# A change to a kernel

A Trainium2 kernel in raw Bass. Each change is traced through the code before it is run; then its result is given, and at the end why.

## The inputs

From the reference program:

~~~python
D_MODEL = 1024
BATCH = 1
SEQ = 512
DEPTH = 1
DEC_BATCH = 8
DEC_SEQ = 1
PAST_LEN = 4096
PAGE_SIZE = 128
N_META = 16
MLA_HEADS = 8
Q_LORA = 384
KV_LORA = 256
NOPE_DIM = 64
ROPE_DIM = 32
V_DIM = 64
ROPE_THETA = 10000.0
Q_BLOCK = 128
RET_HEADS = 4
RET_DK = 128
RET_DV = 128
RET_CHUNK = 128
D_FF = 2816
CONV_W = 3
LN_EPS = 1e-5
RMS_EPS = 1e-6
ALPHA = (2 * DEPTH) ** 0.25
BETA = (8 * DEPTH) ** -0.25
IN_SIZES = (Q_LORA, KV_LORA, ROPE_DIM, RET_HEADS * RET_DK, RET_HEADS * RET_DK, RET_HEADS * RET_DV, RET_HEADS * RET_DV, D_MODEL, D_MODEL)
N_IN = Q_LORA + KV_LORA + ROPE_DIM + 2 * RET_HEADS * RET_DK + 2 * RET_HEADS * RET_DV + 2 * D_MODEL
kernel_name = 'mla_retention_convffn_hybrid_step'
~~~

The reference program's inputs, by name, type and shape:

~~~text
x_prompt: float32 [1, 512, 1024]
x_sample: float32 [8, 1, 1024]
cache_kv_latent: float32 [1, 320, 128, 256]
cache_k_rope: float32 [1, 320, 128, 32]
state_retention: float32 [1, 8, 4, 128, 128]
state_ffn_conv: float32 [1, 8, 2, 2816]
page_table: int32 [8, 32]
meta_tokens: float32 [16, 1024]
ln0_g: float32 [1024]
ln0_b: float32 [1024]
w_in: float32 [1, 1024, 4768]
q_norm_g: float32 [1, 384]
kv_norm_g: float32 [1, 256]
w_uq: float32 [1, 384, 8, 96]
w_uk: float32 [1, 256, 8, 64]
w_uv: float32 [1, 256, 8, 64]
ret_gn_g: float32 [1, 512]
w_attn_out: float32 [1, 512, 1024]
w_ret_out: float32 [1, 512, 1024]
w_o: float32 [1, 1024, 1024]
ln1_g: float32 [1, 1024]
ln1_b: float32 [1, 1024]
w_ffn_in: float32 [1, 1024, 5632]
conv_w: float32 [1, 3, 2816]
conv_b: float32 [1, 2816]
w_ffn_out: float32 [1, 2816, 1024]
ln2_g: float32 [1, 1024]
ln2_b: float32 [1, 1024]
~~~

## The kernel

This version passes the check below. Parts that the changes do not touch are left out, as marked.

~~~python
from contextlib import ExitStack, contextmanager
import numpy as np
import concourse.bass as bass
from concourse import mybir
ALU = mybir.AluOpType
ACT = mybir.ActivationFunctionType
F32 = mybir.dt.float32
F32R = mybir.dt.float32r
I32 = mybir.dt.int32
AX = mybir.AxisListType.X
P = 128
D = 1024
KT = D // P
SEQ, META, DEC = 512, 16, 8
COLS = DEC + META + SEQ
HALF = COLS // 2
T0 = DEC + META
NT = 5
# ... lines 19 to 22 left out
DFF = 2816
FT = DFF // P
# ... lines 25 to 36 left out
def tile_cols(t):
    return (0, T0) if t == 0 else (T0 + P * (t - 1), P)
# ... lines 39 to 83 left out
class Count:
    def __init__(self, sem, step=1, start=0):
        self.sem, self.step, self.n, self.term, self.inside = sem, step, start, 0, False
    def add(self, k=1):
        assert not k or not Count.looping or self.inside, f"not declared in the loop: {self.sem}"
        self.n += k
    def after(self, k=1):
        self.add(k)
        assert self.n > 0, f"a wait against zero: {self.sem}"
        return self.term + self.n * self.step
    looping = False
# ... lines 95 to 100 left out
        Count.looping = True
        yield i
        Count.looping = False
# ... lines 104 to 108 left out
def build(nc, ins, outs):
    ctx = ExitStack()
    with ctx:
        consts = {k: nc.inline_tensor(v, name=k + "_const") for k, v in shape_constants().items()}
# ... lines 113 to 123 left out
        XH = fixed("x_hi", [P, KT, COLS], F32R)
        XL = fixed("x_lo", [P, KT, COLS], F32R)
# ... lines 126 to 132 left out
        SQ = fixed("square_consts", [P, 5, P])
        SMALL = fixed("small_consts", [P, 66])
        VT = fixed("vectors_T", [P, 9])
        CV = fixed("conv_T", [P, 88])
        PV = fixed("conv_prev_T", [P, FT, 2 * DEC])
# ... lines 138 to 140 left out
        EPS = fixed("eps", [P, 2])
        STAT = fixed("stats", [P, NT, 2, 6])
        MV = fixed("mean_var", [P, NT, 2])
        SDV = fixed("std", [P, NT])
        RSV = fixed("rstd", [P, NT])
# ... lines 146 to 156 left out
            return nc.alloc_sbuf_tensor_at(name, shape, dt, offset=base + arena + off)
        def plan(start, *items):
            got, off = [], start
            for name, shape, *dt in items:
                got.append(at(name, off, shape, *dt))
# ... lines 162 to 170 stand in the diff
            ("rk", [P, COLS]), ("rv", [P, COLS]), ("rg", [P, COLS]), ("rot_swap", [P, COLS]),
            ("rot_tmp", [P, COLS]), ("rq_dec", [P, 4, P]), ("k_dec", [P, NT, P]), ("v_tok", [P, NT, P]),
            ("k_tok0", [P, P]), ("v_blocks", [P, DEC, P]), ("inner", [P, 4, P]), ("inner0", [P, T0]),
            ("states", [P, NT, P]), ("state_s", [P, DEC, P]), ("o_T", [P, COLS]), ("o_cent", [P, COLS]),
            ("o_sq", [P, COLS]), ("o_rstd", [P, COLS]))
        (CTOK, QN, CNT, MR, KRT, KRO, UQ, UK, TQ, QT, KTB, VB, UKT, SG), e2 = plan(
# ... lines 177 to 181 left out
        (QSQ, RIN), _ = plan(e2, ("lat_sq", [P, 3, COLS]), ("lat_rms", [P, COLS]))
        (EX, SD, PTS), e3 = plan(e2, ("probs", [P, 2, 528]), ("diag", [P, 2, P]), ("probs_T", [P, 2, NT, P]))
        (PGC,), _ = plan(0, ("pages_c", [P, 2, NPAGES, KVL]))
        (CTX, QAB, UV), _ = plan(e3, ("c_tok0", [T0, KVL]), ("q_abs", [P, 2, DEC, HEADS]), ("w_uv", [P, 2, 512]))
        assert PGC.shape[2] * KVL * 4 == 32768
        (PGR, SCB, PB, QRB, SSM, OL, SPART, OPART, QNW, QRW), e4 = plan(
# ... lines 188 to 203 left out
        XS = at("x_sum_T", 84000, [P, KT, COLS])
# ... lines 205 to 214 left out
        PS = ctx.enter_context(nc.psum_tensor("PS", [P, 8, 512], F32))
        def pair(p, lo=0, hi=P):
# ... lines 217 to 219 left out
        def head_space(hh, lo, n, rows=P):
# ... lines 221 to 223 left out
        xT_scr = nc.dram_tensor("x_T_scratch", (P, KT, COLS), F32, kind="Internal").ap()
        g_scr = nc.dram_tensor("gate_scratch", (2, KT, P, COLS), F32, kind="Internal").ap()
        s_free = [sem(f"psum_free{p}") for p in range(4)]
        s_fa = [sem(f"psum_full_for_act{p}") for p in range(4)]
        s_fd = [sem(f"psum_full_for_dve{p}") for p in range(4)]
        s_act, s_dve, s_pool = sem("act_own_order"), sem("dve_own_order"), sem("pool_own_order")
        s_win = [sem(f"weights_landed{j}") for j in range(2)]
        s_whi, s_wsplit, s_done = sem("weights_hi"), sem("weights_split"), sem("slot_done")
        s_x = [sem(f"x_landed{t}") for t in range(NT)]
        names = ("consts_landed consts2_landed vectors_T_ready stats_ready std_ready x_gained x_scaled "
                 "x_normed ln_turned x_hi_ready x_split x_tok_stored swap_ready k_feat q_feat g_ready "
                 "head_done sn_ready state_landed state_stored inner_ready tok_ready ot_ready sq_ready "
                 "sd_ready final_state_stored lat_sq lat_sd lat_normed tok_out_ready out_stored "
                 "head_w_landed proj_done q_heads_ready uk_T_ready scores_full nmax_ready exp_ready "
                 "probs_ready probs_turned probs_back attn_done gate_full gate_stored0 gate_stored1 "
                 "kr_landed idx_in gate_free0 gate_free1 idx_ready rope_pages0 rope_pages1 rope_turned "
                 "rope_back chunk_turned odd_turned ct_act ct_dve pair_scored q_staged parts_back "
# ... lines 241 to 247 stand in the diff
            sem(n)
        s_pg = [[sem(f"pages_landed{j}_{c}") for c in range(NCH)] for j in range(2)]
        S = sems
        w_in = ins["w_in"][0].rearrange("(k p) n -> p k n", p=P)
        w_ffi = ins["w_ffn_in"][0].rearrange("(k p) n -> p k n", p=P)
        w_ffo = ins["w_ffn_out"][0].rearrange("(k p) n -> p k n", p=P)
        w_ao = ins["w_attn_out"][0].rearrange("(k p) n -> p k n", p=P)
        w_ro = ins["w_ret_out"][0].rearrange("(k p) n -> p k n", p=P)
        w_o = ins["w_o"][0].rearrange("(k p) n -> p k n", p=P)
        w_uq = ins["w_uq"][0].rearrange("(k p) h n -> p k h n", p=P)
        w_uk = ins["w_uk"][0].rearrange("(k p) h n -> p k (h n)", p=P)
        w_uv = ins["w_uv"][0].rearrange("(k p) h n -> p k (h n)", p=P)
# ... lines 260 to 270 left out
        COL_A, COL_B = slice(0, T0 + 2 * P), slice(T0 + 2 * P, COLS)
# ... lines 272 to 276 left out
        def evac_cols(t):
            c0, r = tile_cols(t)
            return slice(c0, c0 + r), r
# ... lines 280 to 283 left out
        def _(sp):
# ... lines 285 to 288 left out
            def slot(par, parts, first=False):
                if not first:
                    sp.wait_ge(raw_free.sem, raw_free.after())
                for dst, src in parts:
                    sp.dma_start(dst, src).then_inc(s_win[par], 16)
            def cols_slot(n, w, c0, c1, nk=8, k0=0, first=False):
                par = buf(n)
                slot(par, [(RAW[:, par, 0:nk, 0:P], w[:, k0:k0 + nk, bass.ds(c0, P)]),
# ... lines 297 to 319 stand in the diff
            sp.dma_start(HC[:], consts["ret_head"].ap()).then_inc(c2, 16)
            sp.dma_start(SMALL[:], consts["small"].ap()).then_inc(c2, 16)
            sp.dma_start(CN[:].rearrange("p a b -> p (a b)"),
                         ins["state_ffn_conv"][0].rearrange("b j f -> (b j) f")).then_inc(c2, 16)
            for q in range(4):
                sp.dma_start(PTI[q:P:4, :], ins["page_table"].rearrange("b j -> j b"),
                             allow_slow_non_contiguous=True).then_inc(c2, 16)
            st_dram = ins["state_retention"][0].rearrange("b h k v -> k b h v")
# ... lines 328 to 331 left out
            def state_store(h):
                sp.wait_ge(inner.sem, inner.after())
                sp.dma_start(outs[4][0, 0, bass.ds(h, 1)].rearrange("h k v -> k (h v)"), RS[:, NT - 1, :]
                             ).then_inc(S["final_state_stored"], 16)
                sp.wait_ge(sn.sem, sn.after())
                sp.dma_start(sto_dram[:, :, bass.ds(h, 1), :].rearrange("k b h v -> k b (h v)"), ST[:]
# ... lines 338 to 344 stand in the diff
                cols_slot(0, w_in, i * P + (OFF_RK + P), i * P + (OFF_RV + P))
                cols_slot(1, w_in, i * P + (OFF_RQ + P), i * P + (OFF_RG + P))
                state_store(i)
                sp.wait_ge(ot.sem, ot.after())
# ... lines 349 to 361 left out
            sp.dma_start(MR[64:P, :], consts["mla_rope"].ap()).then_inc(S["idx_in"], 16)
            sp.dma_start(UV[:], w_uv).then_inc(S["idx_in"], 16)
            def head_weights(p):
                hw = S["head_w_landed"]
                for hh in range(2):
                    src = w_uq[:, :, bass.ds(p * 2 + hh, 1), :].rearrange("p k h n -> p k (h n)")
                    sp.dma_start(UQ[:, :, hh, 0:QD_], src[:, :, 0:QD_]).then_inc(hw, 16)
                    sp.dma_start(UQ[:, :, hh, QD_:QD_ + 16], src[:, :, QD_ - 16:QD_]).then_inc(hw, 16)
                    sp.dma_start(UQ[:, :, hh, QD_ + 16:P], src[:, :, NOPE:NOPE + 16]).then_inc(hw, 16)
# ... lines 371 to 373 left out
            def store(dst, src):
                sp.dma_start(dst, src).then_inc(S["out_stored"], 16)
# ... lines 376 to 408 left out
            sp.wait_ge(s_done, N_MERGE + 6)
# ... lines 410 to 413 left out
            for j, name in enumerate(("ln1_g", "ln1_b")):
                sp.dma_start(GB1[:, j, :], ins[name][0].partition_broadcast(P)).then_inc(S["gb_landed"], 16)
# ... lines 416 to 420 left out
            for part, nf in enumerate(FFN_TILES):
# ... lines 422 to 430 left out
                if part == 0:
                    sp.wait_ge(S["x_normed"], 2 * NT)
                    for j, name in enumerate(("ln2_g", "ln2_b")):
                        sp.dma_start(GB2[:, j, :], ins[name][0].partition_broadcast(P)).then_inc(S["gb_landed"], 16)
# ... lines 435 to 439 left out
            for b in range(DEC):
                k, r = divmod(b, 4)
                store(outs[9][0, b, 1].rearrange("(f p) -> f p", p=P), CST[r:4 * FT:4, 1 + k, :])
            y_out = Count(S["x_normed"], start=2 * NT)
# ... lines 444 to 451 left out
        def _(pool):
            chain = Count(S["pool_own_order"])
            turned = Count(S["ln_turned"])
            scaled, gb = Count(S["x_scaled"]), Count(S["gb_landed"], 16)
            def norm_end(x, t, bias):
                r = tile_cols(t)[1]
# ... lines 458 to 469 stand in the diff
                nc.gpsimd.tensor_copy(
                    IDB[:, par, :], IDX[:, bass.ds(b, 1), :].rearrange("p b c -> p (b c)")).then_inc(chain.sem, 1)
                pool.wait_ge(chain.sem, chain.after())
            def chunk(par, c):
# ... lines 474 to 497 left out
            with loop(pool, 3, {chain: 2, s_full: 2, weighed: 2 * NCH}) as i:
                for par in range(2):
                    pool.wait_ge(s_full.sem, s_full.after())
                    rows_of(par, i * 2 + (2 + par))
                    pool.sem_inc(S["go_on"])
                    rope_page(par)
                    for c in range(NCH):
                        pool.wait_ge(weighed.sem, weighed.after())
                        pool.sem_inc(S["go_on"])
                        chunk(par, c)
            pool.wait_ge(gb.sem, gb.after(4))
            for t in range(NT):
                norm_end(YK, t, GB2)
        @block.scalar
        def _(act):
            chain = Count(S["act_own_order"])
            landed = [Count(s_win[j], 16) for j in range(2)]
            reuse = Count(s_done)
            done = Count(s_done)
            fa = [Count(s_fa[p]) for p in range(4)]
            def hi(n, nk=8, first=False):
                par = buf(n)
                act.wait_ge(landed[par].sem, landed[par].after(2))
# ... lines 521 to 528 stand in the diff
                nc.scalar.activation(SDV[0:r, t:t + 1], MV[0:r, t, 1:2], ACT.Sqrt, bias=EPS[0:r, 0:1]
                                     ).then_inc(S["std_ready"], 1)
# ... lines 531 to 554 stand in the diff
                    ins_ = nc.scalar.activation(two(SW[lo:lo + 64, :]), pair(0, 64 - lo, 128 - lo), ACT.Copy,
                                                scale=scale)
                ins_.then_inc(S["swap_ready"], 1)
            def centred():
                act.wait_ge(fa[2].sem, fa[2].after())
                nc.scalar.activation(two(OC[:]), pair(2), ACT.Copy)
                nc.scalar.activation(two(OSQ[:]), pair(2), ACT.Square).then_inc(S["sq_ready"], 1)
            def deviation():
                act.wait_ge(fa[3].sem, fa[3].after())
                nc.scalar.activation(two(ORS[:]), pair(3), ACT.Sqrt, bias=EPS[:, 0:1]).then_inc(S["sd_ready"], 1)
            def ret_head(prev, n_next):
                if prev:
                    hi(1)
                act.wait_ge(fa[0].sem, fa[0].after())
                if prev:
# ... lines 570 to 572 left out
                nc.scalar.activation(two(RV[:]), pair(1), ACT.Copy).then_inc(s_free[1], 1)
# ... lines 574 to 598 left out
            nc.scalar.activation(two(QN[:, 0, :]), pair(0), ACT.Copy).then_inc(s_free[0], 1)
            act.wait_ge(done.sem, done.after())
            nc.scalar.activation(two(QN[:, 1, :]), pair(1), ACT.Copy).then_inc(s_free[1], 1)
            act.wait_ge(fa[0].sem, fa[0].after())
            nc.scalar.activation(two(QN[:, 2, :]), pair(0), ACT.Copy).then_inc(chain.sem, 1)
# ... lines 604 to 612 left out
            nc.scalar.activation(two(CNT[:, 0, :]), pair(0), ACT.Copy).then_inc(s_free[0], 1)
            act.wait_ge(done.sem, done.after())
            nc.scalar.activation(two(CNT[:, 1, :]), pair(1), ACT.Copy).then_inc(chain.sem, 1)
# ... lines 616 to 624 left out
            act.sem_inc(S["gate_stored0"], 16)
            act.sem_inc(S["gate_stored1"], 16)
# ... lines 627 to 696 left out
            def exp_sample(par):
                act.wait_ge(shifted.sem, shifted.after())
                nc.scalar.activation(PB[:, par, 0:33], SCB[:, par], ACT.Exp, scale=SCALE).then_inc(S["exp_s"], 1)
            def parts_back(a):
                act.wait_ge(scored.sem, scored.after())
                nc.scalar.activation(SPART[:, a, :], PS[:, 4 + a, :], ACT.Copy).then_inc(S["parts_back"], 1)
            def rope_back(par, half, bank):
                act.wait_ge(rope_t.sem, rope_t.after())
                nc.scalar.activation(RTT[:, par, 4 * half:4 * half + 4, :].rearrange("p c s -> p (c s)"),
                                     PS[:, bank, :], ACT.Copy).then_inc(S["rope_back"], 1)
            def ret_hi():
                act.wait_ge(S["pv_chunk"], (DEC - 2) * NCH + 5)
                nc.scalar.activation(BH[:], BT[:], ACT.Copy).then_inc(S["ab_hi"], 1)
# ... lines 710 to 734 left out
            hi(N_MERGE + 2, 4)
            act.wait_ge(S["a_done"], 1)
            nc.scalar.activation(AH[:], AT[:], ACT.Copy).then_inc(S["ab_hi"], 1)
            hi(N_MERGE + 3, 4)
            m_added = Count(S["m_added"])
            def merged_hi(jj):
                act.wait_ge(m_added.sem, m_added.after())
                nc.scalar.activation(MH[:, 2 * jj:2 * jj + 2, :], GWA[:], ACT.Copy, scale=0.5).then_inc(S["m_hi"], 1)
            hi(N_MERGE + 4, 4)
            merged_hi(0)
            hi(N_MERGE + 5, 4)
            merged_hi(1)
            hi(N_MERGE + 6, 4)
            hi(N_MERGE + 7, 4)
            hi(N_O)
# ... lines 750 to 760 stand in the diff
                for j in range(2):
                    last = nc.scalar.activation(XH[:, 4 * j:4 * j + 4, cols], PS[:, 5 + 2 * j, :].rearrange(
                        "p (k c) -> p k c", c=P)[:, :, 0:r], ACT.Copy)
                last.then_inc(S["x_hi_ready"], 1)
            def hi_behind(n, tiles):
                act.wait_ge(S["o_full"], tiles)
                reuse.add(-1)
                hi(n)
            hi_behind(N_O + 2, 2)
            hi_behind(N_O + 3, 4)
            deviation_of(0)
            hi_behind(N_OB, 10)
            deviation_of(1)
            row_hi(0)
            hi_behind(N_OB + 1, 12)
            deviation_of(2)
# ... lines 777 to 787 left out
            def conv_start(m, f):
# ... lines 789 to 793 left out
                nc.scalar.activation(AB[:, m, 2 + HALF - DEC:], PS[:, 2 * m + 1, 0:HALF], ACT.Copy).then_inc(chain.sem, 1)
# ... lines 795 to 797 left out
                nc.scalar.activation(css(f), PS[:, 2 * m, 0:DEC].rearrange("p (k r) -> p k r", k=2),
                                     ACT.Copy).then_inc(s_free[m], 1)
                act.wait_ge(chain.sem, chain.after(0))
                nc.scalar.activation(ACC[:, m, DEC:], AB[:, m, 0:META + SEQ], ACT.Identity,
                                     scale=CV[:, bass.ds(f, 1)], bias=CV[:, bass.ds(f + 3 * FT, 1)])
# ... lines 803 to 805 left out
            for part, nf in enumerate(FFN_TILES):
                f0 = sum(FFN_TILES[:part])
                def ffn_in_pair(i, next_a, next_b):
# ... lines 809 to 814 left out
                    for m in range(2):
                        act.wait_ge(h_ready.sem, h_ready.after())
                        nc.scalar.activation(FH[:, bass.ds(i * 2 + m, 1), :].rearrange("p a c -> p (a c)"), HF[:, m],
                                             ACT.Copy).then_inc(S["h_hi"], 1)
# ... lines 819 to 828 left out
                def out_cols(jj, hi_a, hi_b):
                    act.wait_ge(done.sem, done.after())
                    hi_a()
                    if not last:
                        act.wait_ge(fa[0].sem, fa[0].after())
                        nc.scalar.activation(two(TT[:, bass.ds(jj * 2, 1), :].rearrange("p a c -> p (a c)")), pair(0),
                                             ACT.Copy).then_inc(s_free[0], 1)
                    act.wait_ge(done.sem, done.after())
                    if not last:
                        nc.scalar.activation(two(TT[:, bass.ds(jj * 2 + 1, 1), :].rearrange("p a c -> p (a c)")),
                                             pair(1), ACT.Copy).then_inc(s_free[1], 1)
# ... lines 840 to 852 left out
        def _(dve):
            chain = Count(S["dve_own_order"])
            whi = Count(s_whi)
            fd = [Count(s_fd[p]) for p in range(4)]
            done = Count(s_done)
            V = nc.vector
            def lo(n, nk=8):
                par = buf(n)
                dve.wait_ge(whi.sem, whi.after())
                V.tensor_tensor(WL[:, par, 0:nk], RAW[:, par, 0:nk], WH[:, par, 0:nk].bitcast(F32), ALU.subtract
                                ).then_inc(s_wsplit, 1)
            def lo_quarter(n, q):
                par, k = buf(n), slice(2 * q, 2 * q + 2)
                if q == 0:
                    dve.wait_ge(whi.sem, whi.after())
                last = V.tensor_tensor(WL[:, par, k], RAW[:, par, k], WH[:, par, k].bitcast(F32), ALU.subtract)
                if q == 3:
                    last.then_inc(s_wsplit, 1)
            std, x_hi = Count(S["std_ready"]), Count(S["x_hi_ready"])
            def norm_begin(x, t, gain):
                r = tile_cols(t)[1]
                for j in range(2):
                    V.bn_stats(STAT[0:r, t, j, :], x[0:r, t, 512 * j:512 * j + 512]).then_inc(chain.sem, 1)
                    chain.add()
                dve.wait_ge(chain.sem, chain.after(0))
                V.bn_aggr(MV[0:r, t, :], STAT[0:r, t, :, :].rearrange("p a b -> p (a b)")).then_inc(S["stats_ready"], 1)
                dve.wait_ge(stats.sem, stats.after())
                V.scalar_tensor_tensor(x[0:r, t, :], x[0:r, t, :], MV[0:r, t, 0:1], gain[0:r, 0, :], ALU.subtract,
                                       ALU.mult).then_inc(chain.sem, 1)
# ... lines 882 to 916 stand in the diff
            c2 = Count(S["consts2_landed"], 16)
            dve.wait_ge(c2.sem, c2.after(8))
            def rotate(dst, scale, s_out):
                dve.wait_ge(swap_ready.sem, swap_ready.after())
                V.tensor_tensor(TP[:], SW[:], RR[:, 1, :], ALU.mult)
                V.scalar_tensor_tensor(two(dst), pair(0), scale, two(RR[:, 0, :]), ALU.mult, ALU.mult).then_inc(chain.sem, 1)
                dve.wait_ge(chain.sem, chain.after())
                V.tensor_tensor(dst, dst, TP[:], ALU.add).then_inc(s_out, 1)
# ... lines 925 to 927 left out
            def outputs_back(h):
                dve.wait_ge(fd[3].sem, fd[3].after())
                V.tensor_copy(OT[:, DEC:T0], PS[:, 7, DEC:T0])
                V.tensor_copy(OT[:, T0:], PS[:, 6, :])
                dve.wait_ge(fd[2].sem, fd[2].after())
                dve.wait_ge(state_landed.sem, state_landed.after())
                V.scalar_tensor_tensor(ST[:].rearrange("p (a b) v -> p a (b v)", a=2),
                                       ST[:].rearrange("p (a b) v -> p a (b v)", a=2), head_const(h, C_G1, 1),
                                       PS[:, 4:6, :], ALU.mult, ALU.add).then_inc(S["sn_ready"], 1)
            def sample_back():
                dve.wait_ge(fd[3].sem, fd[3].after())
                V.tensor_copy(OT[:, 0:DEC], PS[:, 6, 0:DEC]).then_inc(S["ot_ready"], 1)
            def readout(h):
                dve.wait_ge(sd_ready.sem, sd_ready.after())
                dve.wait_ge(g_ready.sem, g_ready.after())
                V.reciprocal(ORS[:], ORS[:]).then_inc(chain.sem, 1)
                dve.wait_ge(chain.sem, chain.after())
                V.tensor_tensor(OC[:], OC[:], ORS[:], ALU.mult).then_inc(chain.sem, 1)
# ... lines 946 to 950 left out
            def ret_head(h, prev):
# ... lines 952 to 962 left out
                dve.wait_ge(fd[2].sem, fd[2].after())
# ... lines 964 to 966 left out
                dve.wait_ge(fd[3].sem, fd[3].after())
# ... lines 968 to 974 left out
                dve.wait_ge(fd[2].sem, fd[2].after())
                dve.wait_ge(fd[3].sem, fd[3].after())
# ... lines 977 to 998 left out
            V.tensor_scalar(IDX[:, :, NCH], PTI[:], 4.0, SMALL[:, 24:25], ALU.mult, ALU.add).then_inc(chain.sem, 1)
# ... lines 1000 to 1011 left out
            def rotated(p, j):
                dve.wait_ge(chain.sem, chain.after(0))
                V.tensor_tensor(two(TQ[R0, 0, :]), pair(p, 96, 128), two(MR[R1, :]), ALU.mult)
                V.tensor_tensor(two(TQ[R0, 1, :]), pair(p, 64, 96), two(MR[R0, :]), ALU.mult).then_inc(chain.sem, 1)
                dve.wait_ge(chain.sem, chain.after())
            rotated(1, 0)
            for j in range(2):
                V.tensor_tensor(KTB[R0, j, :], TQ[R0, 0, :], TQ[R0, 1, :], ALU.add).then_inc(chain.sem, 1)
# ... lines 1020 to 1022 left out
            V.tensor_tensor(KRT[0:32, :], TQ[R0, 0, :], TQ[R0, 1, :], ALU.add).then_inc(s_free[1], 1)
# ... lines 1024 to 1214 left out
            merge_full = Count(S["merge_full"])
# ... lines 1216 to 1272 left out
            o_full = Count(S["o_full"])
# ... lines 1274 to 1278 left out
            row_full = Count(S["row_full"])
# ... lines 1280 to 1300 left out
                V.scalar_tensor_tensor(y, y, RSV[0:r, t:t + 1], GB1[0:r, 1, :], ALU.mult, ALU.add).then_inc(S["x_normed"], 1)
# ... lines 1302 to 1349 left out
            def residual(t):
                p = t % 2
                r = tile_cols(t)[1]
                dve.wait_ge(fd[p].sem, fd[p].after())
# ... lines 1354 to 1357 left out
            first, gelu, h_hi = Count(S["conv_first"]), Count(S["gelu_done"]), Count(S["h_hi"])
            def conv(m, f):
                dve.wait_ge(first.sem, first.after())
                V.scalar_tensor_tensor(ACC[:, m, DEC:], AB[:, m, 1:1 + META + SEQ],
                                       CV[:, bass.ds(f + FT, 1)], ACC[:, m, DEC:], ALU.mult, ALU.add).then_inc(chain.sem, 1)
                chain.add()
                V.scalar_tensor_tensor(
                    ACC[:, m, 0:DEC], PV[:, bass.ds(f, 1), 1:2 * DEC:2].rearrange("p a c -> p (a c)"),
                    CV[:, bass.ds(f + FT, 1)], ACC[:, m, 0:DEC], ALU.mult, ALU.add).then_inc(chain.sem, 1)
# ... lines 1367 to 1369 left out
                V.scalar_tensor_tensor(
                    ACC[:, m, 0:DEC].rearrange("p (k r) -> p k r", k=2), css(f), CV[:, bass.ds(f + 2 * FT, 1)],
                    ACC[:, m, 0:DEC].rearrange("p (k r) -> p k r", k=2), ALU.mult, ALU.add).then_inc(S["conv_acc"], 1)
            for part, nf in enumerate(FFN_TILES):
# ... lines 1374 to 1377 left out
                def ffn_in_pair(i, next_a, next_b, skip):
# ... lines 1379 to 1381 left out
                    for m in range(2):
                        if m == 0:
                            dve.wait_ge(fd[2].sem, fd[2].after())
# ... lines 1385 to 1387 left out
                        V.tensor_tensor(two(HF[:, m]), two(GL[:, m]), pair(2 + m), ALU.mult).then_inc(S["h_ready"], 1)
                    for m in range(2):
                        dve.wait_ge(h_hi.sem, h_hi.after())
                        fm = bass.ds(i * 2 + m, 1)
                        V.tensor_tensor(FL[:, fm, :].rearrange("p a c -> p (a c)"), HF[:, m],
                                        FH[:, fm, :].rearrange("p a c -> p (a c)").bitcast(F32), ALU.subtract
                                        ).then_inc(s_free[2 + m], 1)
# ... lines 1395 to 1400 left out
                def out_cols(jj, lo_a, lo_b):
                    lo_a()
                    if last_part:
                        tt = TT[:, bass.ds(jj * 2, 2), :]
                        for m in range(2):
                            if m == 0:
                                dve.wait_ge(fd[0].sem, fd[0].after())
# ... lines 1408 to 1410 left out
                            V.tensor_tensor(two(t_), two(t_), pair(m), ALU.add).then_inc(s_free[m], 1)
# ... lines 1412 to 1421 left out
            dve.wait_ge(fd[3].sem, fd[3].after())
            V.tensor_copy(CST[0:2 * FT, 0, :], PS[0:2 * FT, 6, 0:P]).then_inc(S["cst_ready"], 1)
            for k in range(2):
                V.tensor_copy(CST[0:4 * FT, 1 + k, :], PS[0:4 * FT, 7, k * P:(k + 1) * P]).then_inc(S["cst_ready"], 1)
            dve.wait_ge(S["x_normed"], 2 * NT)
# ... lines 1427 to 1432 left out
        def _(pe):
            T = nc.tensor
            free = [Count(s_free[p]) for p in range(4)]
            split = Count(s_wsplit)
            def tile(par, m, nk, xh, xl, k0, p, done=None, start=True, stop=True, halves=(0, 1), ks=None):
                for k in ks or range(nk):
                    for w, xs in ((WH, (xh, xl)), (WL, (xh,))):
                        for j, x in enumerate(xs):
                            for half in halves:
                                bank = 2 * p + half
                                last = T.matmul(PS[:, bank, 0:HALF], w[:, par, k, m * P:(m + 1) * P],
                                                x[:, k0 + k, half * HALF:(half + 1) * HALF],
                                                start=start and k == 0 and w is WH and j == 0,
                                                stop=stop and k == nk - 1 and w is WL)
                if done is not None:
                    last.then_inc(done, 1)
            def small(p, lhs, rhs, done):
                for half in range(2):
                    for i, (a, b) in enumerate(zip(lhs, rhs)):
# ... lines 1452 to 1465 stand in the diff
                    pe.wait_ge(taken.sem, taken.after())
                c, r = evac_cols(t)
                for k in range(KT):
                    last = T.transpose(PS[0:r, 2 * (t % 2) + k // 4, (k % 4) * P:(k % 4 + 1) * P], TT[:, k, c],
                                       IDENT)
                last.then_inc(s_fd[t % 2], 1)
            pe.sem_inc(s_free[0], 1)
            pe.sem_inc(s_free[1], 1)
            pe.sem_inc(s_free[2], 1)
# ... lines 1475 to 1500 stand in the diff
            def outputs():
                pe.wait_ge(inner.sem, inner.after())
                for t in range(1, NT):
                    out = PS[:, 6, P * (t - 1):P * t]
                    T.matmul(out, VTOK[:, t, :], INT[:, t - 1, :], start=True, stop=False)
                    T.matmul(out, RS[:, t - 1, :], RQD[:, t - 1, :], start=False, stop=True)
                T.matmul(PS[:, 7, 0:T0], VTOK[0:T0, 0, :], IN0[0:T0, :], start=True, stop=True).then_inc(s_fd[3], 1)
# ... lines 1508 to 1510 left out
                last.then_inc(s_fd[2], 1)
            def sample_out():
# ... lines 1513 to 1515 left out
                last.then_inc(s_fd[3], 1)
            def centre():
                pe.wait_ge(ot.sem, ot.after())
                small(2, [CENTRE], [OT], s_fa[2])
            def variance():
# ... lines 1521 to 1539 stand in the diff
                if prev:
                    variance()
                tile(1, 0, 8, XH, XL, 0, 0, s_fa[0], ks=range(4, 8))
                if not prev:
                    pe.wait_ge(free[2].sem, free[2].after())
                pe.wait_ge(free[1].sem, free[1].after())
                for t in range(1, NT):
                    c, _ = evac_cols(t)
                    T.transpose(PS[:, 4, P * (t - 1):P * t], RK[:, c], IDENT)
                    last = T.transpose(PS[:, 5, P * (t - 1):P * t], RV[:, c], IDENT)
                last.then_inc(s_fd[2], 1)
                if prev:
                    pe.wait_ge(sd.sem, sd.after())
                else:
                    pe.wait_ge(free[3].sem, free[3].after())
                T.transpose(PS[0:T0, 6, 0:P], RK[:, 0:T0], IDENT)
                T.transpose(PS[0:T0, 6, P:2 * P], RV[:, 0:T0], IDENT).then_inc(s_fd[3], 1)
# ... lines 1557 to 1559 left out
                for t in range(1, NT):
                    c, _ = evac_cols(t)
                    T.matmul(PS[:, 4, P * (t - 1):P * t], RK[:, c], RQ[:, c], start=True, stop=True)
                    last = T.matmul(PS[:, 5, P * (t - 1):P * t], KDEC[:, t, :], VTOK[:, t, :], start=True, stop=True)
                last.then_inc(s_fd[2], 1)
                T.matmul(PS[0:T0, 6, 0:T0], RK[:, 0:T0], RQ[:, 0:T0], start=True, stop=True)
                T.matmul(PS[:, 6, P:2 * P], KDEC[0:T0, 0, :], VTOK[0:T0, 0, :], start=True, stop=True
                         ).then_inc(s_fd[3], 1)
# ... lines 1568 to 1578 left out
            pe.wait_ge(split.sem, split.after())
            tile(0, 0, 8, XH, XL, 0, 0, s_fa[0])
            tile(0, 1, 8, XH, XL, 0, 1, s_done)
            pe.wait_ge(split.sem, split.after())
            pe.wait_ge(free[0].sem, free[0].after())
            tile(1, 0, 8, XH, XL, 0, 0, s_fa[0])
            pe.wait_ge(free[1].sem, free[1].after())
# ... lines 1586 to 1588 left out
            pe.wait_ge(split.sem, split.after())
            tile(0, 0, 8, XH, XL, 0, 0, s_fa[0])
            pe.wait_ge(free[1].sem, free[1].after())
# ... lines 1592 to 1596 left out
            for t in range(1, NT):
                c, _ = evac_cols(t)
# ... lines 1599 to 1601 left out
            last.then_inc(s_fd[2], 1)
            for j in range(2):
                T.transpose(PS[0:T0, 6, j * P:(j + 1) * P], CNT[:, j, 0:T0], IDENT)
            for t in range(1, NT):
                c, _ = evac_cols(t)
                T.transpose(PS[:, 7, ROPE * (t - 1):ROPE * t], KRT[0:ROPE, c], IDENT[0:ROPE, 0:ROPE])
            T.transpose(PS[0:T0, 7, P:P + ROPE], KRT[0:ROPE, 0:T0], IDENT[0:ROPE, 0:ROPE]).then_inc(s_fd[3], 1)
            tok_out = Count(S["tok_out_ready"])
            pe.wait_ge(free[0].sem, free[0].after())
            pe.sem_inc(S["gate_free0"], 1)
            pe.sem_inc(S["gate_free1"], 1)
# ... lines 1613 to 1615 left out
            def gate(g, k_range=range(8)):
                half = g % 2
                if 0 in k_range:
                    if g % 4 == 0:
                        pe.wait_ge(split.sem, split.after())
# ... lines 1621 to 1628 left out
                if 7 in k_range:
                    last.then_inc(s_done if g % 4 == 3 else S["gate_full"], 1)
# ... lines 1631 to 1641 left out
            def turn_probs(s):
                t, hh = divmod(s, 2)
                pe.wait_ge(probs.sem, probs.after())
                pe.sem_inc(S["go_on"])
# ... lines 1646 to 2020 left out
def kernel(**inputs):
# ... lines 2022 to 2026 left out
    arrays, ins, outs = {}, {}, []
    for name in _INS:
        a = _np.ascontiguousarray(inputs[name])
        arrays[f"in_{name}_dram"] = a
        ins[name] = nc.dram_tensor(f"in_{name}_dram", a.shape, _mybir.dt.from_np(a.dtype), kind="ExternalInput").ap()
    for i, shape in enumerate(_OUTS):
        outs.append(nc.dram_tensor(f"out_{i}_dram", shape, _mybir.dt.float32, kind="ExternalOutput").ap())
# ... lines 2034 to 2036 left out
~~~

## The check

Each version is built for the chip and then run in the instruction-level simulator with its race detector on. The run must end, and the outputs must be finite and agree with the reference within bounds. A version can fail by a data race, a semaphore race, a deadlock, NaN or inf, wrong values, a read of memory that it has not written, or a refusal by the build. The simulator fills memory that was never written with NaN and refuses most reads of bytes that still belong to an earlier tile.

## Change 1, to the kernel above

~~~diff
--- before.py
+++ after.py
@@ -162,9 +162,9 @@
                 off += -(-int(np.prod(shape[1:])) * 4 // 32) * 32
             return got, off
         IDENT, ONES, MEAN, CENTRE, CAUSAL = (SQ[:, j, :] for j in range(5))
-        (XK, GB0), e0 = plan(0, ("x_tok", [P, NT, D]), ("ln0_gb", [P, 2, D]))
+        (XK,), e0 = plan(0, ("x_tok", [P, NT, D]))
         e0 = max(e0, 32768)
-        (VR, CN), _ = plan(e0 + 21760, ("vec_rows", [P, 2, P]), ("conv_rows", [16, 2, 1408]))
+        (VR, CN, LN0), _ = plan(e0 + 21760, ("vec_rows", [P, 2, P]), ("conv_rows", [16, 2, 1408]), ("ln0_T", [P, 2 * KT]))
         (RR, HC, RQ, RK, RV, RG, SW, TP, RQD, KDEC, VTOK, KTOK0, VBLK, INT, IN0, RS, ST, OT, OC, OSQ,
          ORS), e1 = plan(
             e0, ("ret_rope", [P, 2, COLS]), ("ret_head", [P, RH, 2 * P + T0 + 8]), ("rq", [P, COLS]),
@@ -241,7 +241,7 @@
                  "o_parts lat_turned s_full s_bank_free mx_ready mx_turned dg_ready "
                  "mx_spread shifted exp_s sum_ready sum_spread rs_ready pv_chunk pv_full olat_ready "
                  "a_s_full a_done ab_hi ab_split gates_back0 gates_back1 gates_back2 gates_back3 m_added m_hi m_split y_back x_summed "
-                 "merge_full merge_taken o_full o_taken row_full row_taken "
+                 "ln0_ready x_feat conv_turned conv_taken merge_full merge_taken o_full o_taken row_full row_taken "
                  "back_taken gb_landed gain0_landed bias0_landed conv_first conv_acc gelu_done h_ready "
                  "h_hi cst_ready go_on rows_zeroed qrb_ready").split()
         for n in names:
@@ -297,23 +297,11 @@
                            (RAW[:, par, 0:nk, P:2 * P], w[:, k0:k0 + nk, bass.ds(c1, P)])], first)
             sp.dma_start(XK[0:DEC, 0, :], ins["x_sample"][:, 0, :]).then_inc(s_x[0], 16)
             sp.dma_start(XK[DEC:T0, 0, :], ins["meta_tokens"]).then_inc(s_x[0], 16)
-            sp.dma_start(GB0[:, 0, :], ins["ln0_g"].partition_broadcast(P)).then_inc(S["gain0_landed"], 16)
-            for t in range(1, NT):
+            for t in range(1, 3):
                 sp.dma_start(XK[:, t, :], ins["x_prompt"][0, P * (t - 1):P * t, :]).then_inc(s_x[t], 16)
-                if t == 1:
-                    sp.dma_start(GB0[:, 1, :], ins["ln0_b"].partition_broadcast(P)).then_inc(S["bias0_landed"], 16)
-            sp.dma_start(SQ[:], consts["square"].ap()).then_inc(S["consts_landed"], 16)
-            row = 0
-            for name, k in (("q_norm_g", 3), ("kv_norm_g", 2), ("ret_gn_g", 4)):
-                sp.dma_start(VR[row:row + k, 0, :], ins[name][0].rearrange("(k p) -> k p", p=P)
-                             ).then_inc(S["consts_landed"], 16)
-                row += k
-            for j in range(3):
-                sp.dma_start(VR[j * FT:(j + 1) * FT, 1, :],
-                             ins["conv_w"][0, j].rearrange("(k p) -> k p", p=P)).then_inc(S["consts_landed"], 16)
-            sp.dma_start(VR[3 * FT:4 * FT, 1, :],
-                         ins["conv_b"][0].rearrange("(k p) -> k p", p=P)).then_inc(S["consts_landed"], 16)
             cols_slot(0, w_in, OFF_RK, OFF_RV, first=True)
+            for t in range(3, NT):
+                sp.dma_start(XK[:, t, :], ins["x_prompt"][0, P * (t - 1):P * t, :]).then_inc(s_x[t], 16)
             cols_slot(1, w_in, OFF_RQ, OFF_RG, first=True)
             c2 = S["consts2_landed"]
             sp.dma_start(RR[:], consts["ret_rope"].ap()).then_inc(c2, 16)
@@ -338,7 +326,7 @@
                              ).then_inc(S["state_stored"], 16)
                 sp.wait_ge(state_stored.sem, state_stored.after())
             state_load(0)
-            sp.wait_ge(S["x_summed"], 1)
+            sp.wait_ge(S["x_feat"], 5)
             sp.dma_start(xT_scr, XS[:]).then_inc(S["x_tok_stored"], 16)
             ot = Count(S["ot_ready"])
             with loop(sp, RH - 1, {raw_free: 2, ot: 1, inner: 1, sn: 1, state_stored: 1}) as i:
@@ -458,12 +446,6 @@
                 pool.wait_ge(scaled.sem, scaled.after())
                 nc.gpsimd.tensor_tensor(x[0:r, t, :], x[0:r, t, :], bias[0:r, 1, :], ALU.add
                                         ).then_inc(S["x_normed"], 1)
-            pool.wait_ge(S["bias0_landed"], 16)
-            for t in range(NT):
-                norm_end(XK, t, GB0)
-            pool.wait_ge(turned.sem, turned.after(NT))
-            pool.wait_ge(S["x_split"], NT)
-            nc.gpsimd.tensor_tensor(XS[:], XH[:].bitcast(F32), XL[:].bitcast(F32), ALU.add).then_inc(S["x_summed"], 1)
             lat_rows = ins["cache_kv_latent"][0].rearrange("n (q r) c -> (n q) (r c)", q=32)
             rope_rows = ins["cache_k_rope"][0].rearrange("n (q r) c -> (n q) (r c)", q=4)
             def rows_of(par, b):
@@ -521,8 +503,25 @@
                 if not first:
                     act.wait_ge(reuse.sem, reuse.after())
                 nc.scalar.activation(WH[:, par, 0:nk], RAW[:, par, 0:nk], ACT.Copy).then_inc(s_whi, 1)
+            act.dma_start(SQ[:], consts["square"].ap()).then_inc(S["consts_landed"], 16)
+            row = 0
+            for name, k in (("q_norm_g", 3), ("kv_norm_g", 2), ("ret_gn_g", 4), ("ln0_g", 8), ("ln0_b", 8)):
+                rows_in = ins[name] if k == 8 else ins[name][0]
+                act.dma_start(VR[row:row + k, 0, :], rows_in.rearrange("(k p) -> k p", p=P)
+                              ).then_inc(S["consts_landed"], 16)
+                row += k
+            for j in range(3):
+                act.dma_start(VR[j * FT:(j + 1) * FT, 1, :],
+                              ins["conv_w"][0, j].rearrange("(k p) -> k p", p=P)).then_inc(S["consts_landed"], 16)
+            act.dma_start(VR[3 * FT:4 * FT, 1, :],
+                          ins["conv_b"][0].rearrange("(k p) -> k p", p=P)).then_inc(S["consts_landed"], 16)
             stats, turned = Count(S["stats_ready"]), Count(S["ln_turned"])
             gained = Count(S["x_gained"])
+            def deviation_of(t):
+                r = tile_cols(t)[1]
+                act.wait_ge(stats.sem, stats.after())
+                nc.scalar.activation(SDV[0:r, t:t + 1], MV[0:r, t, 1:2], ACT.Sqrt, bias=EPS[0:r, 0:1]
+                                     ).then_inc(S["std_ready"], 1)
             def scale_rows(x, t):
                 r = tile_cols(t)[1]
                 act.wait_ge(stats.sem, stats.after())
@@ -531,24 +530,37 @@
                 act.wait_ge(gained.sem, gained.after())
                 nc.scalar.activation(x[0:r, t, :], x[0:r, t, :], ACT.Identity, scale=RSV[0:r, t:t + 1]
                                      ).then_inc(S["x_scaled"], 1)
-            def turned_hi(t):
-                act.wait_ge(turned.sem, turned.after())
-                cols, r = evac_cols(t)
-                bank = 4 + 2 * (t % 2)
-                nc.scalar.activation(XH[:, :, cols], PS[:, bank:bank + 2, :].rearrange(
-                    "p a (k c) -> p (a k) c", c=P)[:, :, 0:r], ACT.Copy).then_inc(S["x_hi_ready"], 1)
-            def norm_to_features(x, early_hi=None):
-                for t in range(NT):
-                    scale_rows(x, t)
-                    if t >= 2:
-                        turned_hi(t - 2)
-                    if t == 3 and early_hi:
-                        hi(0, first=True)
-                turned_hi(NT - 2)
-                if early_hi:
-                    hi(1, first=True)
-                turned_hi(NT - 1)
-            norm_to_features(XK, True)
+            def feat(ks, t0, t1):
+                cols = slice(tile_cols(t0)[0], sum(tile_cols(t1)))
+                for k in ks:
+                    src = PS[:, 4 + k // 2, 256 * (k % 2):256 * (k % 2) + 256] if t0 else PS[:, 2, T0 * k:T0 * (k + 1)]
+                    last = nc.scalar.activation(XS[:, k, cols], src, ACT.Identity, scale=LN0[:, k:k + 1],
+                                                bias=LN0[:, KT + k:KT + k + 1])
+                last.then_inc(S["x_feat"], 1)
+            def feat_hi(k0, cols):
+                act.wait_ge(feats.sem, feats.after())
+                nc.scalar.activation(XH[:, k0:k0 + 4, cols], XS[:, k0:k0 + 4, cols], ACT.Copy).then_inc(S["x_hi_ready"], 1)
+            feats = Count(S["x_feat"], start=1)
+            deviation_of(0)
+            deviation_of(1)
+            act.wait_ge(S["ln0_ready"], 1)
+            act.wait_ge(turned.sem, turned.after())
+            feat(range(KT), 0, 0)
+            deviation_of(2)
+            hi(0, first=True)
+            act.wait_ge(turned.sem, turned.after(2))
+            feat(range(4), 1, 2)
+            feat_hi(0, COL_A)
+            feat(range(4, KT), 1, 2)
+            feat_hi(4, COL_A)
+            deviation_of(3)
+            deviation_of(4)
+            hi(1, first=True)
+            act.wait_ge(turned.sem, turned.after(2))
+            feat(range(4), 3, 4)
+            feat_hi(0, COL_B)
+            feat(range(4, KT), 3, 4)
+            feat_hi(4, COL_B)
             k_feat, q_feat, head_done = Count(S["k_feat"]), Count(S["q_feat"]), Count(S["head_done"])
             def swap(scale):
                 for lo in (0, 64):
@@ -750,11 +762,6 @@
             merged_hi(2)
             hi(N_O + 1)
             merged_hi(3)
-            def deviation_of(t):
-                r = tile_cols(t)[1]
-                act.wait_ge(stats.sem, stats.after())
-                nc.scalar.activation(SDV[0:r, t:t + 1], MV[0:r, t, 1:2], ACT.Sqrt, bias=EPS[0:r, 0:1]
-                                     ).then_inc(S["std_ready"], 1)
             def row_hi(t):
                 act.wait_ge(turned.sem, turned.after())
                 cols, r = evac_cols(t)
@@ -882,35 +889,53 @@
                 chain.add()
                 dve.wait_ge(std.sem, std.after())
                 V.reciprocal(RSV[0:r, t:t + 1], SDV[0:r, t:t + 1]).then_inc(S["x_gained"], 1)
-            def turned_lo(t):
-                c, r = evac_cols(t)
-                bank = 4 + 2 * (t % 2)
-                dve.wait_ge(x_hi.sem, x_hi.after())
-                V.tensor_tensor(XL[:, :, c], PS[:, bank:bank + 2, :].rearrange(
-                    "p a (k c) -> p (a k) c", c=P)[:, :, 0:r], XH[:, :, c].bitcast(F32), ALU.subtract
-                                ).then_inc(S["x_split"], 1)
             stats, gb = Count(S["stats_ready"]), Count(S["gb_landed"], 16)
             V.memset(EPS[:, 0:1], LN_EPS)
             V.memset(EPS[:, 1:2], RMS_EPS)
-            for t in range(NT):
-                dve.wait_ge(s_x[t], 32 if t == 0 else 16)
-                if t == 0:
-                    dve.wait_ge(S["gain0_landed"], 16)
-                norm_begin(XK, t, GB0)
-                if t >= 3:
-                    turned_lo(t - 3)
-            lo(0)
-            turned_lo(NT - 3)
-            turned_lo(NT - 2)
+            def x_stats(t):
+                r = tile_cols(t)[1]
+                dve.wait_ge(s_x[t], 16 if t else 32)
+                for j in range(2):
+                    V.bn_stats(STAT[0:r, t, j, :], XK[0:r, t, 512 * j:512 * j + 512]).then_inc(chain.sem, 1)
+                    chain.add()
+                dve.wait_ge(chain.sem, chain.after(0))
+                V.bn_aggr(MV[0:r, t, :], STAT[0:r, t, :, :].rearrange("p a b -> p (a b)")).then_inc(S["stats_ready"], 1)
+                stats.add()
+            def x_norm(t):
+                r = tile_cols(t)[1]
+                dve.wait_ge(std.sem, std.after())
+                V.reciprocal(RSV[0:r, t:t + 1], SDV[0:r, t:t + 1]).then_inc(chain.sem, 1)
+                dve.wait_ge(chain.sem, chain.after())
+                V.tensor_scalar(XK[0:r, t, :], XK[0:r, t, :], MV[0:r, t, 0:1], RSV[0:r, t:t + 1], ALU.subtract, ALU.mult
+                                ).then_inc(S["x_normed"], 1)
+            def feat_lo(k0, cols):
+                dve.wait_ge(x_hi.sem, x_hi.after())
+                V.tensor_tensor(XL[:, k0:k0 + 4, cols], XS[:, k0:k0 + 4, cols], XH[:, k0:k0 + 4, cols].bitcast(F32),
+                                ALU.subtract).then_inc(S["x_split"], 1)
+            x_stats(0)
+            x_stats(1)
+            x_norm(0)
             dve.wait_ge(fd[0].sem, fd[0].after())
+            V.tensor_copy(LN0[:], PS[:, 0, 9:9 + 2 * KT]).then_inc(S["ln0_ready"], 1)
+            x_stats(2)
+            x_norm(1)
             V.tensor_copy(CV[:], PS[:, 1, 0:4 * FT])
             V.tensor_copy(VT[:], PS[:, 0, 0:9]).then_inc(S["vectors_T_ready"], 1)
-            turned_lo(NT - 1)
-            lo(1)
+            x_norm(2)
+            lo(0)
+            x_stats(3)
+            feat_lo(0, COL_A)
+            x_norm(3)
+            feat_lo(4, COL_A)
+            x_stats(4)
+            x_norm(4)
+            feat_lo(0, COL_B)
+            feat_lo(4, COL_B)
             vt = Count(S["vectors_T_ready"])
             dve.wait_ge(vt.sem, vt.after())
-            dve.wait_ge(fd[1].sem, fd[1].after())
-            V.tensor_copy(PV[:].rearrange("p f c -> p (f c)"), PS[:, 2, 0:2 * DEC * FT]).then_inc(s_free[1], 1)
+            dve.wait_ge(S["conv_turned"], 1)
+            V.tensor_copy(PV[:].rearrange("p f c -> p (f c)"), PS[:, 3, 0:2 * DEC * FT]).then_inc(S["conv_taken"], 1)
+            lo(1)
             swap_ready, q_feat = Count(S["swap_ready"]), Count(S["q_feat"])
             state_landed, sd_ready, g_ready = Count(S["state_landed"], 16), Count(S["sd_ready"]), Count(S["g_ready"])
             final_stored = Count(S["final_state_stored"], 16)
@@ -1452,14 +1477,13 @@
                         last = T.matmul(PS[:, 2 * p + half, 0:HALF], a, b[:, half * HALF:(half + 1) * HALF],
                                         start=i == 0, stop=i == len(lhs) - 1)
                 last.then_inc(done, 1)
-            def forward(x, t):
-                if t >= 2:
-                    pe.wait_ge(x_split.sem, x_split.after())
+            def x_forward(t):
                 pe.wait_ge(normed.sem, normed.after())
                 r = tile_cols(t)[1]
                 for k in range(KT):
-                    last = T.transpose(PS[:, 4 + 2 * (t % 2) + k // 4, (k % 4) * P:(k % 4) * P + r],
-                                       x[0:r, t, k * P:(k + 1) * P], IDENT[0:r, 0:r])
+                    out = PS[:, 4 + k // 2, 256 * (k % 2) + P * ((t - 1) % 2):256 * (k % 2) + P * ((t - 1) % 2) + P]
+                    last = T.transpose(out if t else PS[:, 2, T0 * k:T0 * (k + 1)], XK[0:r, t, k * P:(k + 1) * P],
+                                       IDENT[0:r, 0:r])
                 last.then_inc(S["ln_turned"], 1)
             def backward(t):
                 if t >= 2:
@@ -1475,26 +1499,34 @@
             pe.sem_inc(s_free[3], 1)
             x_split, normed, taken = Count(S["x_split"]), Count(S["x_normed"]), Count(S["back_taken"])
             c1, c2 = Count(S["consts_landed"], 16), Count(S["consts2_landed"], 16)
-            pe.wait_ge(c1.sem, c1.after(8))
-            pe.wait_ge(free[0].sem, free[0].after())
-            T.transpose(PS[:, 0, 0:9], VR[0:9, 0, :], IDENT[0:9, 0:9])
+            pe.wait_ge(c1.sem, c1.after(10))
+            T.transpose(PS[:, 0, 0:9 + 2 * KT], VR[0:9 + 2 * KT, 0, :], IDENT[0:9 + 2 * KT, 0:9 + 2 * KT])
             T.transpose(PS[:, 1, 0:4 * FT], VR[0:4 * FT, 1, :], IDENT[0:4 * FT, 0:4 * FT]).then_inc(s_fd[0], 1)
-            pe.wait_ge(free[2].sem, free[2].after())
-            pe.wait_ge(free[3].sem, free[3].after())
-            for t in range(NT):
-                forward(XK, t)
-            pe.wait_ge(x_split.sem, x_split.after(2))
-            pe.sem_inc(s_free[2], 1)
-            pe.sem_inc(s_free[3], 1)
-            vt = Count(S["vectors_T_ready"])
-            pe.wait_ge(vt.sem, vt.after())
-            pe.sem_inc(s_free[0], 1)
-            pe.wait_ge(c2.sem, c2.after(8))
-            pe.wait_ge(free[1].sem, free[1].after())
-            rows = CN[:].rearrange("p a b -> p (a b)")
-            for f in range(FT):
-                last = T.transpose(PS[:, 2, 16 * f:16 * f + 16], rows[:, f * P:(f + 1) * P], IDENT[0:16, 0:16])
-            last.then_inc(s_fd[1], 1)
+            for t in range(3):
+                x_forward(t)
+            def first_slot():
+                pe.wait_ge(split.sem, split.after())
+                pe.wait_ge(S["vectors_T_ready"], 1)
+                pe.wait_ge(x_split.sem, x_split.after())
+                tile(0, 0, 8, XH, XL, 0, 0, halves=(0,), ks=range(4))
+                pe.wait_ge(x_split.sem, x_split.after())
+                tile(0, 0, 8, XH, XL, 0, 0, halves=(0,), ks=range(4, 8))
+                pe.wait_ge(S["x_feat"], 3)
+                x_forward(3)
+                tile(0, 1, 8, XH, XL, 0, 1, halves=(0,), ks=range(4))
+                x_forward(4)
+                tile(0, 1, 8, XH, XL, 0, 1, halves=(0,), ks=range(4, 8))
+                pe.wait_ge(c2.sem, c2.after(8))
+                rows = CN[:].rearrange("p a b -> p (a b)")
+                for f in range(FT):
+                    last = T.transpose(PS[:, 3, 16 * f:16 * f + 16], rows[:, f * P:(f + 1) * P], IDENT[0:16, 0:16])
+                last.then_inc(S["conv_turned"], 1)
+                pe.wait_ge(x_split.sem, x_split.after())
+                tile(0, 0, 8, XH, XL, 0, 0, halves=(1,), ks=range(4))
+                pe.wait_ge(x_split.sem, x_split.after())
+                tile(0, 0, 8, XH, XL, 0, 0, s_fa[0], halves=(1,), ks=range(4, 8))
+                pe.wait_ge(S["conv_taken"], 1)
+                tile(0, 1, 8, XH, XL, 0, 1, s_done, halves=(1,))
             k_feat, q_feat, g_ready = Count(S["k_feat"]), Count(S["q_feat"]), Count(S["g_ready"])
             inner, sn, ot = Count(S["inner_ready"]), Count(S["sn_ready"]), Count(S["ot_ready"])
             sq, sd, tok = Count(S["sq_ready"]), Count(S["sd_ready"]), Count(S["tok_ready"])
@@ -1521,19 +1553,17 @@
                 pe.wait_ge(sq.sem, sq.after())
                 small(3, [MEAN], [OSQ], s_fa[3])
             def ret_head(prev):
-                pe.wait_ge(split.sem, split.after())
-                if not prev:
-                    pe.wait_ge(free[0].sem, free[0].after())
-                tile(0, 0, 8, XH, XL, 0, 0, s_fa[0])
-                if prev:
+                if prev:
+                    pe.wait_ge(split.sem, split.after())
+                    tile(0, 0, 8, XH, XL, 0, 0, s_fa[0])
                     outputs()
                     pe.wait_ge(g_ready.sem, g_ready.after())
-                else:
-                    pe.wait_ge(free[1].sem, free[1].after())
-                tile(0, 1, 8, XH, XL, 0, 1, s_done)
-                if prev:
+                    tile(0, 1, 8, XH, XL, 0, 1, s_done)
                     sample_out()
                     centre()
+                else:
+                    pe.wait_ge(free[0].sem, free[0].after())
+                    first_slot()
                 pe.wait_ge(split.sem, split.after())
                 pe.wait_ge(k_feat.sem, k_feat.after())
                 tile(1, 0, 8, XH, XL, 0, 0, ks=range(4))
~~~

### Trace

**Step 1. Hunks in order.**
- Layout: GB0 leaves the XK plan. LN0 `[P,16]` goes behind VR and CN.
- Names: `ln0_ready x_feat conv_turned conv_taken` are added.
- SP: prompt tiles 3 and 4 move behind slot 0. The VR and SQ loads leave SP, and the `xT_scr` store now waits `x_feat >= 5`.
- Pool: the XK bias adds and the XS sum are removed.
- ACT: takes the SQ/VR loads, adds `feat`, `feat_hi` and an earlier `deviation_of`, and drops `norm_to_features`.
- DVE: `x_stats`, `x_norm` and `feat_lo` replace `norm_begin(XK)` and `turned_lo`. The PV copy now reads bank 3 and increments `conv_taken` in place of `s_free[1]`.
- PE: `x_forward` uses banks 2 and 4-7. `first_slot` is new, and the waits on `free[0..3]` and increments of `s_free` around the start change.

**Step 2. Layout.** XK is 5·1024·4 = 20480 B, so e0 = 32768 as before. RR 4288 + HC 4608 + six buffers of 2144 = 21760, so VR starts where RQD does. LN0 sits 1024 + 11264 = 12288 past that, inside INT (11776 to 13824). Can INT be written while ACT still reads LN0? INT belongs to the head, whose scores follow `first_slot`, which waits on `x_split`. The last `x_split` follows the last `feat_hi`, itself behind the last `feat`. Closed. XS at 84000 lies above e1 = 32768 + 21760 + 29152 = 83680.

**Step 3. Loads.** `consts_landed` gets 1 + 5 + 3 + 1 = 10 DMAs, and PE waits `c1.after(10)`, which is 160, the full total. VR rows are 3+2+4+8+8 = 25 = `9 + 2 * KT`, and the LN0 columns 9 to 24 match the copy `PS[:, 0, 9:9 + 2 * KT]`.

**Step 4. Statistics.** `x_stats` adds two to `chain` and waits with `after(0)`. `stats.add()` keeps DVE's count in step. `deviation_of` waits for each `stats_ready`, and `x_norm` waits for each `std_ready`. EPS memsets precede the first `stats_ready` on DVE. The RSV reciprocal is followed by a chain wait. `x_normed` gets NT increments from DVE where Pool gave NT, so `2*NT` later still fits.

**Step 5. ACT and PSUM.** `x_forward(0)` writes bank 2, columns 24k to 24k+24, 192 in all. Tiles 1 and 2 write banks 4 to 7 in columns 0 and 128 of each 256. `feat` reads the same 256. Is bank 4 overwritten by tile 3 while ACT reads tiles 1 and 2? `pe.wait_ge(S["x_feat"], 3)` comes first, and the third increment is `feat(range(4, KT), 1, 2)`. That wait also frees bank 2 for `tile(0, 1, ..., halves=(0,))`. `feats` starts at 1, so `feat_hi` waits 2, 3, 4, 5, matching the increments.

**Step 6. Split matmuls.** COL_A covers columns 0 to 280, and half 0 needs 0 to 268. The first two `x_split` waits guard k 0-3 and 4-7, and the last two guard half 1. Banks 0 and 1 are taken after `vectors_T_ready`, which follows the LN0, CV and VT copies in DVE order. Bank 3 receives the CN transposes, and half 1 of pair 1 waits `conv_taken`. The DVE order (`lo(0)`, feat_lo, x_norm(3), x_norm(4), PV, `lo(1)`) and PE order show no cycle: PE reaches `x_forward(3)` before DVE needs anything of COL_B, and ACT reaches `deviation_of(3)` after only COL_A work.

**Step 7. The free counters.** The removed waits are listed against the increments.
- `free[0]`: before, initial increment plus one after `vt`, with two waits. Now one of each. Balanced.
- `free[2]`: before, initial plus one after the split, two waits. Now initial and the one wait in `if not prev:`. Balanced. `free[3]` likewise. The banks themselves are covered by `x_split`.
- `free[1]`: before, the initial `pe.sem_inc(s_free[1], 1)` was paired with the wait before the CN transposes, and the PV copy's increment with the wait before `tile(0, 1, ...)`. The third wait, before the RK/RV transposes, was for 3, reached by `nc.scalar.activation(two(RV[:]), pair(1), ACT.Copy).then_inc(s_free[1], 1)`.

Now PV increments `conv_taken`, and both earlier `free[1]` waits are gone, but the initial increment remains: it stands at a line no hunk touches. Values: initial 1, RV copy 2. The first wait on PE is now `pe.wait_ge(free[1].sem, free[1].after())` before the transposes, with n = 1, so the wait is for 1. PE's own initial increment meets it.

**Step 8. Does another line order the RV write before its read?** PE passes `tile(0, 1, ..., s_done, halves=(1,))`, a `split` wait for slot 1, the `k_feat` wait and `tile(1, 0, ...)`. The `split` comes from `lo(1)`, behind `hi(1)`, both before V is evacuated. `k_feat` follows DVE's rotation, which needs ACT's swap of pair 0. Lines 570 to 572 of ACT's head, which could place the swap relative to the RV copy, are left out. If the swap comes first, nothing orders `T.transpose(PS[:, 5, ...], RV[:, c], IDENT)` after the ACT write of RV. If it comes after, head 0 would be covered by `k_feat`.

**Step 9. Later uses.** The lag persists. A loop head that waits once on `free[1]` and copies RV once waits for 2, already met by head 0. In the latent phase `activation(two(QN[:, 1, :]), pair(1), ...).then_inc(s_free[1], 1)` is paired with PE's later `pe.wait_ge(free[1].sem, free[1].after())`. One short, that wait can be met by an earlier evacuation, and the new matmuls may write banks 2 and 3 while ACT reads them. The PSUM notes in the Trainium skill say a TensorE write against a ScalarE read of one bank and quadrant is a collision that hardware does not arbitrate. So even the covering order in step 8 leaves unordered accesses.

**Step 10. Which kind of failure.** Could it hang? The waits are too low, never too high. A semaphore race? The initial increment and the RV increments come in a fixed order. NaN in RV? The 48 matmuls of `tile(1, 0, ...)` stand between the V result and the transposes, while the RV copy is one ACT instruction, so the bytes are probably there in time. The missing order is still visible to the race detector.

**Step 11. Forecast.** The rest of the change closes: layout, DMA counts, PSUM banks, split matmuls. The fault is `s_free[1]`, whose initial increment lost its wait, leaving every later `free[1]` wait one short. The first expected report is a data race between ACT's RV copy and PE's RV transposes in the first head, or at the next reuse of pair 1. Unseen lines leave only slight doubt.

Verdict before the run: it fails with a data race (chance of passing: 6 in 100).

### Result

The version failed with a data race.

~~~text
RaceCondition: Single-core race (core 0)
READ(rv_84) without proper synchronization with prior op WRITE(rv_84) which is Activation instruction #48, but this READ is only synchronized with Activation instructions through #47.
Prior Instruction I-886 : ACT Activation wait:S[slot_done]>=1 out=[dt.float32@rv_84_set:[[536, 128], [1, 536]]] in=[dt.float32@PS_set+1024:[[4096, 128], [512, 2], [1, 268]], 0, 1, 0] func=ActivationFunctionType.Copy  update:S[psum_free1]++1
Current Instruction I-3489 :  PE Matmult out=[dt.float32@PS_set+2560:[[4096, 128], [1, 128]]] in=[dt.float32@square_consts_57_set:[[640, 128], [1, 128]], dt.float32@rv_84_set+24:[[536, 128], [1, 128]]] start_tensor_calc=True stop_tensor_calc=True is_transpose=True tile_size=(128, 128) tile_position=(0, 0) 
~~~

## Trying a fix

Steps 7 and 8 found it: I-886, Activation #48, writes RV and raises `psum_free1`; I-3489 transposes RV from column 24 into bank 5, ordered only through #47. The unpaired `pe.sem_inc(s_free[1], 1)` meets its wait. Removing it restores every later pairing; the other initial increments still have waits.

~~~diff
--- before.py
+++ after.py
@@ -1495,5 +1495,4 @@
                 last.then_inc(s_fd[t % 2], 1)
             pe.sem_inc(s_free[0], 1)
-            pe.sem_inc(s_free[1], 1)
             pe.sem_inc(s_free[2], 1)
             pe.sem_inc(s_free[3], 1)
~~~

The first `free[1]` wait, for 1, can now be met only by the RV copy of head 0, and that copy needs only `slot_done`, which PE raises before the wait, so no cycle arises. Later waits and increments pair again. A left-out wait on a fixed count, or a race further on that the first report hid, remains possible. The printed counters `x_split`, `x_normed`, `x_scaled` and `free[0]`, `free[2]`, `free[3]` balance, so passing is likely. Chance of passing: 85 in 100.

The patched version passed the check.

The pass confirms that the RV transposes are now ordered after the RV copy; the patched version was not run on a chip. The patch cures the fault and gives up nothing of the change. A `free[1]` wait ahead of pair 1's first matmuls would serve too. "needs only `slot_done`" is false: `act.wait_ge(fa[0].sem, fa[0].after())` also precedes that copy. "every later pairing" and the `x_scaled` balance rest partly on left-out lines.

## Why change 1 failed

The rule is the code's own: `Count.after` asks for the number of increments that the counter has counted so far, by its waits, by `add` or by `start`, so every increment that can come before the awaited one, an initial one included, must be in that count. Before the change the three waits asked for 1, 2 and 3, and the RV copy gave the third increment; that protected the transposes.

On a chip nothing orders the read after the write, so a stale RV is possible. 48 matmuls lie between them after the `k_feat` wait, so whether it would occur is unsettled (not run).

The trace in hindsight. The forecast was right, by the true cause. Step 7 decided it, and recounting gives the same values. Step 8 left open whether `k_feat` covers the copy, because ACT's swap lines are left out; the message settles that it does not. Step 9's lag in later waits was not reached by the failing run and partly rests on left-out lines; the patched version does not have it, as the unpaired initial increment is gone. Step 10's "probably there in time" is a guess no chip run tests. In step 8, "both before V is evacuated" is shown only for `hi(1)`, which precedes the RV copy in ACT's order; `lo(1)` on DVE follows the PV copy and is not ordered against the RV copy either way, so the step's conclusion that `split` gives no order still holds.

To carry over. When a change removes waits on a counting semaphore or moves an increment to a new name, recount every increment that stays, initial ones included, against the waits that stay: one uncounted increment ahead of a wait can let that wait, and those after it, pass one event early.
